# A change to a kernel

A Trainium2 kernel in Tile for eight cores. Each change is traced through the code before it is run; then its result is given, and at the end why.

## The inputs

From the reference program:

~~~python
D_MODEL = 1024
BATCH = 1
SEQ = 256
DEPTH = 1
N_ATTN_HEADS = 8
HEAD_DIM = 64
ATTN_WIDTH = N_ATTN_HEADS * HEAD_DIM
ROT_DIM = HEAD_DIM // 4
ROPE_THETA = 500000.0
MOBA_BLOCK = 256
MOBA_TOP_K = 3
Q_CHUNK = 64
SSM_WIDTH = D_MODEL // 2
SSM_GROUP = 16
N_SSM_GROUPS = SSM_WIDTH // SSM_GROUP
SSM_STATE = 64
DT_MIN = 1e-3
DT_MAX = 1e-1
D_FF = 2816
CONV_WIDTH = 3
IN_WIDTH = 3 * ATTN_WIDTH + SSM_WIDTH + 2 * D_MODEL
LN_EPS = 1e-5
DEEPNORM_ALPHA = (2.0 * DEPTH) ** 0.25
DEEPNORM_BETA = (8.0 * DEPTH) ** -0.25
NEG_INF = -1e30
kernel_name = 'moba_s5_gated_hybrid_deepnorm_block'
~~~

The reference program's inputs, by name, type and shape, before any split over the cores:

~~~text
x: bfloat16 [1, 256, 1024]
w_in: bfloat16 [1, 1024, 4096]
w_attn_proj: bfloat16 [1, 512, 1024]
ssm_a_re: bfloat16 [1, 32, 64]
ssm_a_im: bfloat16 [1, 32, 64]
ssm_log_dt: bfloat16 [1, 32]
ssm_b_re: bfloat16 [1, 32, 64, 16]
ssm_b_im: bfloat16 [1, 32, 64, 16]
ssm_c_re: bfloat16 [1, 32, 16, 64]
ssm_c_im: bfloat16 [1, 32, 16, 64]
ssm_d: bfloat16 [1, 32, 16]
w_glu: bfloat16 [1, 512, 512]
w_ssm_proj: bfloat16 [1, 512, 1024]
w_out: bfloat16 [1, 1024, 1024]
ln1_g: bfloat16 [1, 1024]
ln1_b: bfloat16 [1, 1024]
w_up: bfloat16 [1, 1024, 5632]
conv_w: bfloat16 [1, 3, 5632]
conv_b: bfloat16 [1, 5632]
w_down: bfloat16 [1, 2816, 1024]
ln2_g: bfloat16 [1, 1024]
ln2_b: bfloat16 [1, 1024]
~~~

## The kernel

This version passes the check below. Parts that the changes do not touch are left out, as marked.

~~~python
import math
import ml_dtypes
import numpy as np
from concourse import bass, mybir
AX = ("core_a", "core_b", "hbm")
BF = mybir.dt.bfloat16
F32 = mybir.dt.float32
I32 = mybir.dt.int32
ACT = mybir.ActivationFunctionType
ALU = mybir.AluOpType
XAX = mybir.AxisListType.X
GROUPS = [list(range(8))]
ALPHA = 2.0 ** 0.25
EPS = 1e-5
L = 4
NCH = 256 // L
NKV = L + 1 + NCH
PIECES = [(0, 8), (8, 8), (16, 6)]
TWO_PI = 2.0 * math.pi
PI_SAFE = 3.1415925
C_COS, C_SIN = 0, 64
NCF = 128
def input_shard_spec():
    return {
        "w_attn_proj": (None, None, AX),
# ... lines 26 to 36 left out
    }
def _const_tables():
    cf = np.zeros((128, NCF), np.float32)
    inv = 500000.0 ** (-np.arange(0, 16, 2, dtype=np.float32) / np.float32(16))
# ... lines 41 to 45 left out
    cb = np.zeros((128, 512), np.float32)
# ... lines 47 to 52 left out
def kernel(tc, ins, outs):
    nc = tc.nc
    V, S, G, T, SP = nc.vector, nc.scalar, nc.gpsimd, nc.tensor, nc.sync
    cf_np, cb_np = _const_tables()
    cf_d = nc.inline_tensor(cf_np, name="const_f32")
    cb_d = nc.inline_tensor(cb_np, name="const_bf16")
    ENG = mybir.EngineType
# ... lines 60 to 64 left out
    ):
        def sb(name, shape, dt=BF):
            return P.tile(shape, dt, name=name, tag=name)
        def ptr(name, shape):
            return PT.tile(shape, BF, name=name, tag="pt")
        def pmm(name, shape=(128, 512)):
            return PM.tile(list(shape), F32, name=name, tag="pm")
        def exchange(parts, behind=()):
            with tc.collective(replica_groups=GROUPS, shared_outs=[p[0] for p in parts], sems=len(parts)) as cc:
                incs = [
                    cc.remote_dma_broadcast_einops(o, i, remote_sem=s, repeat=pat, **({"sizes": {"p": 16}} if "j" in pat else {}))
                    for (o, i, pat), s in zip(parts, cc.sems)
                ]
                for tile_ in behind:
                    G.memset(tile_, 0.0)
                for (o, i, pat), s, inc in zip(parts, cc.sems, incs):
                    cc.wait_inc(s, inc, acquire=[o])
        def w_in_rows(ap, h):
            return ap.rearrange("(q j) n -> q j n", j=8)[:, 4 * h:4 * h + 4, :]
        ones = sb("ones", [128, 512])
# ... lines 85 to 94 left out
        V.tensor_tensor_scan(kv[:, L + 1:], stp[:, 0, :], stp[:, 1, :], -float(L), ALU.mult, ALU.add)
        warm = sb("warm", [1, 8], F32)
        xs = sb("xs", [128, 2, 1024])
        ldt = sb("ldt", [128, 2])
        are = sb("are", [128, 2])
        aim = sb("aim", [128, 2])
        bre = sb("bre", [128, 2, 2, 16])
        cri = sb("cri", [64, 2, 64])
        dsk = sb("dsk", [64, 1])
        ldv = ins["ssm_log_dt"][0].rearrange("(t g) -> g t", g=2)
        cb = sb("cb", [128, 512])
        SP.dma_start(out=xs[:, 0, :], in_=ins["x"][0][0:128, :])
        SP.dma_start(out=are[:], in_=ins["ssm_a_re"][0].flatten().rearrange("(t q) -> q t", q=128))
        SP.dma_start(out=xs[:, 1, :], in_=ins["x"][0][128:256, :])
        S.dma_start(out=ldt[0:64, :], in_=ldv[0].partition_broadcast(64))
        S.activation(warm[:, 0:1], ones[0:1, 0:1], ACT.Exp)
        G.dma_start(out=aim[:], in_=ins["ssm_a_im"][0].flatten().rearrange("(t q) -> q t", q=128))
        G.dma_start(out=ldt[64:128, :], in_=ldv[1].partition_broadcast(64))
        G.dma_start(out=cb[:, 0:128], in_=cb_d[:, 0:128])
        cf = sb("cf", [128, NCF], F32)
        G.dma_start(out=cf[:], in_=cf_d[:, :])
        for c, nm in enumerate(("ssm_b_re", "ssm_b_im")):
            S.dma_start(out=bre[:, c], in_=ins[nm][0].rearrange("(t g) p h -> (g p) t h", g=2))
        for c, nm in enumerate(("ssm_c_re", "ssm_c_im")):
            G.dma_start(out=cri[:, c], in_=ins[nm][0].rearrange("g h p -> (g h) p"))
        G.dma_start(out=dsk[:], in_=ins["ssm_d"][0].rearrange("g h -> (g h)").unsqueeze(1))
        G.dma_start(out=cb[:, 128:512], in_=cb_d[:, 128:512])
        wbd = sb("wbd", [128, 2, 2, L, 64])
        G.memset(wbd[:], 0.0)
        cpbd = sb("cpbd", [128, 2, 2, L + 1, 64])
        G.memset(cpbd[:], 0.0)
        gbw = sb("gbw", [128, 2, 352])
        gb_bc = sb("gb_bc", [128, 2, 1024])
        nms = sb("nms", [128, 2, 4, 32])
        ub = sb("ub", [128, 3, 2, 258])
        G.memset(ub[:, :, :, 0:2], 0.0)
        pid = SP.partition_id()
        w_in = ins["w_in"][0]
        wqkv = sb("wqkv", [128, 8, 3, 64])
        wu = sb("wu", [128, 8, 64])
        def load_win(dst, col, n):
            SP.dma_start(out=dst, in_=w_in[:, bass.ds(pid * n + col, n)].rearrange("(q j) n -> q j n", j=8))
        load_win(wqkv[:, :, 0, :], 0, 64)
        load_win(wqkv[:, :, 1, :], 512, 64)
        load_win(wu[:], 1536, 64)
        load_win(wqkv[:, :, 2, :], 1024, 64)
        wg = sb("wg", [128, 8, 2, 128])
        for i in range(2):
            load_win(wg[:, :, i, :], 2048 + 1024 * i, 128)
        wa = sb("wa", [128, 4, 128])
        SP.dma_start(out=wa[:], in_=ins["w_attn_proj"][0].rearrange("(q j) n -> q j n", j=4))
        wglu = sb("wglu", [128, 4, 512])
        SP.dma_start(out=wglu[:], in_=ins["w_glu"][0].rearrange("(q j) n -> q j n", j=4))
        ws = sb("ws", [128, 4, 128])
        SP.dma_start(out=ws[:], in_=ins["w_ssm_proj"][0].rearrange("(q j) n -> q j n", j=4))
        xo = sb("xo", [128, 2, 128])
        SP.dma_start(out=xo[:], in_=ins["x"][0][:, bass.ds(pid * 128, 128)].rearrange("(a p) n -> p a n", p=128))
        wout = sb("wout", [128, 8, 128])
        SP.dma_start(out=wout[:], in_=ins["w_out"][0].rearrange("(q j) n -> q j n", j=8))
        lnc = sb("lnc", [128, 1])
        gb2 = sb("gb2", [128, 2, 8])
        cwr = sb("cwr", [8, 352])
        rows = sb("rows", [128, 3, 128])
        SP.dma_start(out=lnc[:], in_=ins["ln1_g"][0][bass.ds(pid * 128, 128)].unsqueeze(1))
        for i, nm in enumerate(("ln1_g", "ln1_b")):
            SP.dma_start(out=gb2[:, i, :], in_=ins[nm][0].rearrange("(q j) -> q j", j=8))
        for i in range(2):
            SP.dma_start(out=cwr[3 * i:3 * i + 3, :], in_=ins["conv_w"][0][:, bass.ds(pid * 352 + 2816 * i, 352)])
            SP.dma_start(out=cwr[6 + i:7 + i, :], in_=ins["conv_b"][:, bass.ds(pid * 352 + 2816 * i, 352)])
        wup = sb("wup", [128, 8, 2, 352])
        wdn = [sb("wdn%d" % t, [128, J, 128]) for t, (j0, J) in enumerate(PIECES)]
        wdv = ins["w_down"][0].rearrange("(r f) n -> r f n", r=8)
        def load_up(i, h):
            SP.dma_start(
                out=wup[:, 4 * h:4 * h + 4, i, :],
                in_=w_in_rows(ins["w_up"][0][:, bass.ds(pid * 352 + 2816 * i, 352)], h),
            )
        ident = cb[:, 0:128]
        mask = cb[:, 128:256]
        cosv = cf[:, C_COS:C_COS + 64].rearrange("p (a i r) -> p a i r", a=2, i=2)
        sinv = cf[:, C_SIN:C_SIN + 64].rearrange("p (a i r) -> p a i r", a=2, i=2)
        pf = pmm("pf")
        def keep_clock(n):
            for _ in range(n):
                T.matmul(pf[:], lhsT=ones[:, 0:128], rhs=ones[:], start=True, stop=True)
        keep_clock(5)
        dt_t = sb("dt_t", [128, 2], F32)
        S.activation(dt_t[:], ldt[:], ACT.Exp)
        den = sb("den", [128, 4, 2], F32)
        th = sb("th", [128, 2], F32)
        ar = sb("ar", [128, 2], F32)
        V.tensor_mul(ar[:], are[:], dt_t[:])
        V.tensor_mul(th[:], aim[:], dt_t[:])
        magk = sb("magk", [128, 2, L + 1], F32)
        V.tensor_mul(magk[:], kv[:, 0:L + 1].unsqueeze(1).to_broadcast([128, 2, L + 1]), ar[:].unsqueeze(2).to_broadcast([128, 2, L + 1]))
        angt = sb("angt", [128, 2, NKV], F32)
        V.tensor_mul(angt[:], kv.unsqueeze(1).to_broadcast([128, 2, NKV]), th[:].unsqueeze(2).to_broadcast([128, 2, NKV]))
        mag = sb("mag", [128, 2, L + 1], F32)
        S.activation(mag[:], magk[:], ACT.Exp)
        S.activation(warm[:, 1:2], mag[0:1, 0, 0:1], ACT.Sin)
        qi = sb("qi", [128, 2, NKV], I32)
# ... lines 196 to 203 left out
        V.reciprocal(den[:, 3], den[:, 2])
        xT = sb("xT", [128, 2, 8, 128])
        xsv = xs[:].rearrange("p a (q j) -> p a j q", j=8)
        def x_transpose(a):
            ptx = ptr("pxt", [128, 8, 128])
            for j in range(8):
                T.transpose(ptx[:, j, :], xsv[:, a, j, :], ident)
            return ptx
        ptx0 = x_transpose(0)
        rr1 = sb("rr1", [128, 2, NKV], F32)
        V.scalar_tensor_tensor(rr1[:], sarg[:, 0], -1.0, sarg[:, 0], ALU.mult, ALU.max)
        V.tensor_scalar(sarg[:, 1], rr1[:], -1.0, math.pi / 2, ALU.mult, ALU.add)
        V.tensor_copy(xT[:, 0], ptx0[:])
        ptx1 = x_transpose(1)
        keep_clock(3)
        cri2 = sb("cri2", [64, 2, 2, 64])
        V.tensor_copy(cri2[:], cri[:].unsqueeze(2).to_broadcast([64, 2, 2, 64]))
        sc = sb("sc", [128, 2, 2, NKV], F32)
        S.activation(sc[:], sarg[:], ACT.Sin)
        S.copy(xT[:, 1], ptx1[:])
        pw = sb("pw", [128, 2, 2, L + 1], F32)
        V.tensor_mul(pw[:, 0], mag[:], sc[:, 1, :, 0:L + 1])
        V.tensor_mul(pw[:, 1], mag[:], sc[:, 0, :, 0:L + 1])
        S.activation(warm[:, 2:3], sc[0:1, 0, 0, 0:1], ACT.Exp)
        nn = sb("nn", [128, 2, 2], F32)
        V.tensor_scalar(nn[:, 0], pw[:, 0, :, 1], -1.0, None, ALU.add)
        V.tensor_copy(nn[:, 1], pw[:, 1, :, 1])
        zz = sb("zz", [128, 2, 2, 2], F32)
        V.tensor_mul(zz[:, 0], nn[:], are[:].unsqueeze(1).to_broadcast([128, 2, 2]))
        V.tensor_mul(zz[:, 1], nn[:], aim[:].unsqueeze(1).to_broadcast([128, 2, 2]))
        z0 = sb("z0", [128, 2, 2], F32)
        V.tensor_add(z0[:, 0], zz[:, 0, 0], zz[:, 1, 1])
# ... lines 236 to 246 left out
        sh = [128, 2, L, 16]
        def pb(c):
            return pz[:, c].unsqueeze(3).to_broadcast(sh)
        def bbc(c):
            return bre[:, c].unsqueeze(2).to_broadcast(sh)
        pq = pmm("pq", (128, 2, 2, 64))
        for a in range(2):
            for j in range(8):
                T.matmul(pq[:, a], lhsT=xT[:, a, j, :], rhs=wqkv[:, j, 0:2, :], start=j == 0, stop=j == 7)
        pct = ptr("pct", [128, 2, 64])
        for c in range(2):
            T.transpose(pct[:, c, :], cri2[:, c], cb[0:64, 0:64])
        cTc = sb("cTc", [128, 2, 2, 16])
        for t in range(2):
            for g2 in range(2):
                g = 2 * t + g2
                S.copy(cTc[64 * g2:64 * g2 + 64, :, t, :], pct[64 * g2:64 * g2 + 64, :, 16 * g:16 * g + 16])
        qk = sb("qk", [128, 2, 2, 64])
        rot = sb("rot", [128, 2, 2, 2, 16], F32)
        pu = pmm("pu", (64, 256))
        for j in range(8):
            T.matmul(pu[:], lhsT=wu[:, j, :], rhs=xT[:, :, j, :], start=j == 0, stop=j == 7)
        uT = sb("uT", [128, 256])
        G.tensor_mul(w4[:, 2], pb(0), bbc(1))
        V.tensor_mul(w4[:, 0], pb(0), bbc(0))
        V.tensor_mul(w4[:, 1], pb(1), bbc(1))
        V.tensor_mul(w4[:, 3], pb(1), bbc(0))
        V.tensor_sub(wk[:, :, 0], w4[:, 0], w4[:, 1])
        V.scalar_tensor_tensor(wk[:, :, 1], w4[:, 2], -1.0, w4[:, 3], ALU.mult, ALU.subtract)
        S.copy(qk[:, :, :, 16:64], pq[:, :, :, 16:64])
        V.tensor_mul(rot[:, 0], pq[:, :, :, 0:16], cosv)
        V.tensor_mul(rot[:, 1], pq[:, :, :, 0:16], sinv)
        for t in range(2):
            for g2 in range(2):
                g = 2 * t + g2
                o_, i_ = wbd[64 * g2:64 * g2 + 64, t, :, :, 16 * g:16 * g + 16], wk[64 * g2:64 * g2 + 64, t]
                if t == 0:
                    V.tensor_copy(o_, i_)
                else:
                    S.copy(o_, i_)
        V.tensor_sub(qk[:, :, :, 0:8], rot[:, 0, :, :, 0:8], rot[:, 1, :, :, 8:16])
        V.tensor_add(qk[:, :, :, 8:16], rot[:, 1, :, :, 0:8], rot[:, 0, :, :, 8:16])
        S.copy(uT[0:64, :], pu[:])
        S.copy(uT[64:128, 1:256], pu[:, 0:255])
        dgd = sb("dgd", [64, 64])
        G.tensor_mul(dgd[:], cb[0:64, 0:64], dsk[:, 0:1].to_broadcast([64, 64]))
        cp4 = sb("cp4", [128, 4, 2, L + 1, 16], F32)
        cpc = sb("cpc", [128, 2, 2, L + 1, 16])
        shc = [128, 2, L + 1, 16]
        for n, (c, d) in enumerate(((0, 0), (1, 1), (0, 1), (1, 0))):
            G.tensor_mul(cp4[:, n], cTc[:, c].unsqueeze(2).to_broadcast(shc), pw[:, d].unsqueeze(3).to_broadcast(shc))
        G.tensor_sub(cpc[:, 0], cp4[:, 0], cp4[:, 1])
        G.tensor_add(cpc[:, 1], cp4[:, 2], cp4[:, 3])
        for t in range(2):
            for g2 in range(2):
                g = 2 * t + g2
                G.tensor_copy(cpbd[64 * g2:64 * g2 + 64, :, t, :, 16 * g:16 * g + 16], cpc[64 * g2:64 * g2 + 64, :, t])
        d0 = sb("d0", [128, 2, 2, NCH], F32)
        for c in range(2):
            G.tensor_copy(d0[:, c], mag[:, :, L:L + 1].to_broadcast([128, 2, NCH]))
        G.memset(d0[:, :, :, 0:1], 0.0)
        for w in (gbw, nms):
            G.memset(w[:], 0.0)
        pqt = ptr("pqt", [64, 2, 256])
        for i in range(2):
            for a in range(2):
                T.transpose(pqt[:, i, a * 128:(a + 1) * 128], qk[:, a, i, :], ident)
        qkT = sb("qkT", [64, 2, 256])
        V.tensor_copy(qkT[:], pqt[:])
        pwt = [ptr("pwt", [128, 2, 2, 128]), PM.tile([128, 2, 2, 128], BF, name="pwt1", tag="pm")]
        wT = sb("wT", [128, 2, 2, 2, 128])
        for t in range(2):
            for c in range(2):
                for m in range(L // 2):
                    T.transpose(pwt[t][:, c, m, :], wbd[:, t, c, 2 * m:2 * m + 2, :], ident)
        V.tensor_copy(wT[:, 0], pwt[0][:])
        S.copy(wT[:, 1], pwt[1][:])
        pS = [pmm("pS", (128, 256)) for a in range(2)]
        T.matmul(pS[0][:, 0:128], lhsT=ident, rhs=mask, start=True, stop=False)
        T.matmul(pS[0][:, 0:128], lhsT=qkT[:, 0, 0:128], rhs=qkT[:, 1, 0:128], start=False, stop=True)
        T.matmul(pS[1][:], lhsT=qkT[:, 0, 128:256], rhs=qkT[:, 1, :], start=True, stop=False)
        T.matmul(pS[1][:, 128:256], lhsT=ident, rhs=mask, start=False, stop=True)
        mx = sb("mx", [128, 2], F32)
        nmx = sb("nmx", [128, 2], F32)
        V.reduce_max(mx[:, 0:1], pS[0][:, 0:128], XAX)
        V.reduce_max(mx[:, 1:2], pS[1][:], XAX)
        V.tensor_scalar(nmx[:], mx[:], -0.125, None, ALU.mult)
        pr = sb("pr", [128, 2, 256])
        sm = sb("sm", [128, 2], F32)
        S.activation(pr[:, 0, 0:128], pS[0][:, 0:128], ACT.Exp, bias=nmx[:, 0:1], scale=0.125, accum_out=sm[:, 0:1])
        S.activation(pr[:, 1, :], pS[1][:], ACT.Exp, bias=nmx[:, 1:2], scale=0.125, accum_out=sm[:, 1:2])
        pe = pmm("pe", (128, 2, 2, NCH))
        uTv = uT[:].rearrange("p (j s) -> p s j", s=L)
        for c in range(2):
            for t in range(2):
                for m in range(L // 2):
                    T.matmul(pe[:, c, t, :], lhsT=wT[:, t, c, m, :], rhs=uTv[:, L - 1 - 2 * m, :], start=m == 0, stop=m == L // 2 - 1)
        cos4 = sc[:, 1, :, L + 1:].unsqueeze(1).to_broadcast([128, 2, 2, NCH])
        sin4 = sc[:, 0, :, L + 1:].unsqueeze(1).to_broadcast([128, 2, 2, NCH])
        mm1 = sb("mm1", [128, 2, 2, NCH], F32)
        mm2 = sb("mm2", [128, 2, 2, NCH], F32)
        V.tensor_mul(mm1[:], pe[:], cos4)
        V.tensor_mul(mm2[:], pe[:], sin4)
        ff = sb("ff", [128, 2, 2, NCH], F32)
        V.tensor_sub(ff[:, 0], mm1[:, 0], mm2[:, 1])
        V.tensor_add(ff[:, 1], mm1[:, 1], mm2[:, 0])
        gg = sb("gg", [128, 2, 2, NCH], F32)
        V.tensor_tensor_scan(
            gg[:].rearrange("p a b c -> p (a b c)"), d0[:].rearrange("p a b c -> p (a b c)"),
            ff[:].rearrange("p a b c -> p (a b c)"), 0.0, ALU.mult, ALU.add,
        )
        rs = sb("rs", [128, 2], F32)
        V.reciprocal(rs[:], sm[:])
        pn = sb("pn", [128, 2, 256])
        V.tensor_scalar(pn[:, 0, 0:128], pr[:, 0, 0:128], rs[:, 0:1], None, ALU.mult)
        V.tensor_scalar(pn[:, 1, :], pr[:, 1, :], rs[:, 1:2], None, ALU.mult)
        pv = pmm("pv", (128, 2, 64))
        for a in range(2):
            for j in range(8):
                T.matmul(pv[:, a], lhsT=xT[:, a, j, :], rhs=wqkv[:, j, 2, :], start=j == 0, stop=j == 7)
        vt = sb("vt", [128, 2, 64])
        S.copy(vt[:], pv[:])
        S.activation(warm[:, 3:4], sm[0:1, 1:2], ACT.Gelu_apprx_tanh)
        pg = [pmm("pg", (128, 256)) for i in range(2)]
        def gate_proj(i, j0=0, j1=8):
            for j in range(j0, j1):
                T.matmul(pg[i][:], lhsT=wg[:, j, i, :], rhs=xT[:, :, j, :], start=j == 0, stop=j == 7)
        gate_proj(0)
        gate_proj(1, 0, 2)
        ppt = ptr("ppt", [128, 3, 128])
        T.transpose(ppt[:, 0, :], pn[:, 0, 0:128], ident)
        T.transpose(ppt[:, 1, :], pn[:, 1, 0:128], ident)
        T.transpose(ppt[:, 2, :], pn[:, 1, 128:256], ident)
        pnT = sb("pnT", [128, 3, 128])
        S.copy(pnT[:], ppt[:])
        pk = pmm("pk", (64, L, 64))
        for k in range(L):
            n = 0
            for t in range(2):
                for c in range(2):
                    T.matmul(pk[:, k, :], lhsT=wbd[:, t, c, k, :], rhs=cpbd[:, c, t, 0, :], start=n == 0, stop=n == 3)
                    n += 1
        kT = sb("kT", [64, L, 64])
        S.copy(kT[:], pk[:])
        mm3 = sb("mm3", [128, 2, 2, NCH], F32)
        mm4 = sb("mm4", [128, 2, 2, NCH], F32)
        V.tensor_mul(mm3[:], gg[:], cos4)
        V.tensor_mul(mm4[:], gg[:], sin4)
        hh = sb("hh", [128, 2, 2, NCH])
        V.tensor_add(hh[:, 0], mm3[:, 0], mm4[:, 1])
        V.tensor_sub(hh[:, 1], mm3[:, 1], mm4[:, 0])
        pa = pmm("pa", (64, 256))
        T.matmul(pa[:, 0:128], lhsT=vt[:, 0, :], rhs=pnT[:, 0, :], start=True, stop=True)
        T.matmul(pa[:, 128:256], lhsT=vt[:, 0, :], rhs=pnT[:, 1, :], start=True, stop=False)
        T.matmul(pa[:, 128:256], lhsT=vt[:, 1, :], rhs=pnT[:, 2, :], start=False, stop=True)
        aT = sb("aT", [64, 256])
        S.copy(aT[:], pa[:])
        py = pmm("py", (64, NCH, L))
        uTj = uT[0:64, :].rearrange("p (j s) -> p j s", s=L)
        T.matmul(py[:], lhsT=dgd[:], rhs=uTj, start=True, stop=False)
        for k in range(L):
            T.matmul(py[:, :, k:L], lhsT=kT[:, k, :], rhs=uTj[:, :, 0:L - k], start=False, stop=False)
        n = 0
        for s in range(L):
            for c in range(2):
                for t in range(2):
                    n += 1
                    T.matmul(py[:, 1:NCH, s], lhsT=cpbd[:, c, t, s + 1, :], rhs=hh[:, c, t, 0:NCH - 1], start=False, stop=n == 4 * L)
        yT = sb("yT", [64, 2, 128])
        for a in range(2):
            S.activation(yT[:, a, :], py[:].rearrange("p j s -> p (j s)")[:, a * 128:(a + 1) * 128], ACT.Gelu_apprx_tanh)
        ag = sb("ag", [128, 4, 256])
        yg = sb("yg", [128, 2, 4, 128])
        P4 = "R (p j) f -> S (R p) j f"
        exchange([(ag[:], aT[:], P4), (yg[:, 0], yT[:, 0, :], P4), (yg[:, 1], yT[:, 1, :], P4)], behind=[wup[0:1, 0:1, 0, 0:1]])
        load_up(0, 0)
        load_up(0, 1)
        load_up(1, 0)
        load_up(1, 1)
        gate_proj(1, 2, 8)
        tg = sb("tg", [128, 2, 256], F32)
        ga = sb("ga", [128, 2, 256], F32)
        for i, c in ((0, 0.5), (1, 0.25)):
            S.activation(tg[:, i], pg[i][:], ACT.Tanh, scale=0.5)
            V.tensor_scalar(ga[:, i], tg[:, i], c, c, ALU.mult, ALU.add)
        lncf = sb("lncf", [128, 1], F32)
        V.tensor_copy(lncf[:], lnc[:])
        identf = sb("identf", [128, 128], F32)
        V.tensor_copy(identf[:], ident)
        pA = pmm("pA", (128, 256))
        for j in range(4):
            T.matmul(pA[:], lhsT=wa[:, j, :], rhs=ag[:, j, :], start=j == 0, stop=j == 3)
# ... lines 439 to 443 left out
        pzs = [pmm("pz", (128, 2, 128)) for ii in range(4)]
        def glu_half(ii, a):
            for j in range(4):
                T.matmul(pzs[ii][:, a, :], lhsT=wgluv[:, j, ii, :], rhs=yg[:, a, j, :], start=j == 0, stop=j == 3)
        def glu(ii, a=slice(0, 2)):
            S.activation(tz[:, ii, a], pzs[ii][:, a], ACT.Tanh, scale=0.5)
            V.tensor_mul(s2[:, ii, a], tz[:, ii, a], yg[:, a, ii, :])
        pSs = [pmm("pSs", (128, 128)) for a in range(2)]
        def s_proj(m, j, a, start, stop):
            T.matmul(pSs[a][:], lhsT=ws[:, j, :], rhs=m, start=start, stop=stop)
        for ii, a in ((0, 0), (1, 0), (0, 1), (1, 1), (2, 0), (2, 1), (3, 0), (3, 1)):
# ... lines 455 to 477 left out
        for t, (j0, J) in enumerate(PIECES):
            M = 16 * J
            T.transpose(pcw[0:M, t, :], cwr[:, 16 * j0:16 * (j0 + J)], cb[0:8, 0:8])
        V.tensor_copy(cw[:, 0:2, :], pcw[:, 0:2, :])
        V.tensor_copy(cw[0:96, 2, :], pcw[0:96, 2, :])
        px = [pmm("px", (128, 128)) for a in range(2)]
        for a in range(2):
            for i in range(2):
                T.matmul(px[a][:], lhsT=xo[:, a, :], rhs=cb[:, 256 + 128 * i:384 + 128 * i], start=i == 0, stop=False)
        pgb = pmm("pgb", (128, 352))
        def gb_up(j0, j1):
            for j in range(j0, j1):
                for i in range(2):
                    r = 64 * i + 32 * (j % 2)
                    T.matmul(pgb[r:r + 2, :], lhsT=gb2[:, :, j], rhs=wup[:, j, i, :], start=j < 2, stop=j >= 6, tile_position=(0, r))
        dgc = sb("dgc", [128, 3, 3, 128])
        for t, (j0, J) in enumerate(PIECES):
            M = 16 * J
            for k in range(3):
                V.tensor_scalar(dgc[0:M, t, k, 0:M], cb[0:M, 0:M], cw[0:M, t, 3 + k:4 + k], None, ALU.mult)
        gb_up(0, 8)
        for r in range(0, 128, 32):
            S.copy(gbw[r:r + 2, r // 64, :], pgb[r:r + 2, :])
        rg = sb("rg", [128, 2, 128])
        rb = sb("rb", [128, 2, 128])
        sq = sb("sq", [128, 2, 128])
        rf = sb("rf", [128, 2, 128], F32)
        for a in range(2):
            for j in range(8):
                T.matmul(px[a][:], lhsT=wout[:, j, :], rhs=mg[:, a, j, :], start=False, stop=j == 7)
            V.tensor_scalar(rg[:, a, :], px[a][:], lncf[:, 0:1], None, ALU.mult)
            V.tensor_copy(rb[:, a, :], px[a][:])
            S.activation(sq[:, a, :], rb[:, a, :], ACT.Square)
        for a in range(2):
            S.copy(rf[:, a, :], px[a][:])
        p1 = pmm("p1", (128, 4))
        for i, m in enumerate((rb, sq)):
            for a in range(2):
# ... lines 516 to 525 left out
        for i, nm in enumerate(("ln1_g", "ln1_b", "ln2_g")):
            SP.dma_start(out=rows[:, i, :], in_=ins[nm][0][bass.ds(pid * 128, 128)].partition_broadcast(128))
        for t, (j0, J) in enumerate(PIECES):
            SP.dma_start(out=wdn[t][:], in_=wdv[:, 16 * j0:16 * (j0 + J), :].rearrange("r (p j) n -> r p (j n)", j=J))
        for i, nm in enumerate(("ln2_g", "ln2_b")):
            SP.dma_start(out=gb_bc[:, i, :], in_=ins[nm][0].partition_broadcast(128))
        def token_stats(tag, sg_t):
            red = sb("red" + tag, [128, 2, 2], F32)
            cst = sb("cst" + tag, [128, 6, 2], F32)
            V.reduce_sum(red[:], sg_t[:].rearrange("p r (s a) -> p s a r", s=2), XAX)
            V.scalar_tensor_tensor(cst[:, 1], red[:, 0], -1.0 / 1024, red[:, 0], ALU.mult, ALU.mult)
            V.tensor_add(cst[:, 2], cst[:, 1], red[:, 1])
            V.tensor_scalar(cst[:, 2], cst[:, 2], 0.0, None, ALU.max)
            S.activation(cst[:, 4], cst[:, 2], ACT.Sqrt, bias=epst[:, 0:1], scale=1.0 / 1024)
            V.tensor_scalar(cst[:, 5], red[:, 0], -1.0 / 1024, None, ALU.mult)
            return red, cst
        order = [(t, i) for t in range(3) for i in (0, 1)]
        pups = {}
        def up_main(n, a, js=range(8)):
            t, i = order[n]
            j0, J = PIECES[t]
            M = 16 * J
            if n not in pups:
                pups[n] = pmm("pup", (128, 2, 128))
            p = pups[n]
            if a is None:
                for j in js:
                    T.matmul(p[0:M], lhsT=wup[:, j, i, 16 * j0:16 * (j0 + J)], rhs=rr[:, :, j, :], start=j == 0, stop=False)
                return
            for j in range(8):
                T.matmul(p[0:M, a, :], lhsT=wup[:, j, i, 16 * j0:16 * (j0 + J)], rhs=rr[:, a, j, :], start=False, stop=False)
        def up_close(n):
            t, i = order[n]
            j0, J = PIECES[t]
            M = 16 * J
            T.matmul(pups[n][0:M], lhsT=gbw[:, i, 16 * j0:16 * (j0 + J)], rhs=rw[:], start=False, stop=True)
            V.tensor_mul(ub[0:M, t, i, 2:258], pups[n][0:M], rstd[0:M, :])
        gls = {}
        def conv_gate(t):
            M = 16 * PIECES[t][1]
            pc = pmm("pc", (128, 256))
            for k in range(3):
                T.matmul(pc[0:M, :], lhsT=dgc[0:M, t, k, 0:M], rhs=ub[0:M, t, 1, k:k + 256], start=k == 0, stop=k == 2)
            gls[t] = sb("gl%d" % t, [128, 256])
            S.activation(gls[t][0:M, :], pc[0:M, :], ACT.Gelu_apprx_tanh, bias=cw[0:M, t, 7:8])
        ats = {}
        cvs = {}
        def conv_tap(t):
            M = 16 * PIECES[t][1]
            cv = cvs[t] = sb("cv%d" % t, [128, 2, 256])
            S.activation(cv[0:M, 0], ub[0:M, t, 0, 2:258], ACT.Identity, bias=cw[0:M, t, 6:7], scale=cw[0:M, t, 2:3])
        def conv_val(t):
            M = 16 * PIECES[t][1]
            cv = cvs[t]
            ats[t] = sb("at%d" % t, [128, 256])
            V.scalar_tensor_tensor(cv[0:M, 1], ub[0:M, t, 0, 1:257], cw[0:M, t, 1:2], cv[0:M, 0], ALU.mult, ALU.add)
            V.scalar_tensor_tensor(cv[0:M, 0], ub[0:M, t, 0, 0:256], cw[0:M, t, 0:1], cv[0:M, 1], ALU.mult, ALU.add)
        def conv_out(t, ta=slice(0, 256)):
            M = 16 * PIECES[t][1]
            V.tensor_mul(ats[t][0:M, ta], cvs[t][0:M, 0, ta], gls[t][0:M, ta])
        red, cst = token_stats("a", sg)
        rep4 = [128, 2, 4, 1]
        V.tensor_copy(nms[:, :, :, 0:1], cst[:, 5].unsqueeze(2).unsqueeze(3).to_broadcast(rep4))
        V.tensor_scalar(cst[:, 0], red[:, 0], 1.0 / 1024, None, ALU.mult)
        V.reciprocal(cst[:, 3], cst[:, 4])
        V.tensor_copy(nms[:, :, :, 1:2], cst[:, 4].unsqueeze(2).unsqueeze(3).to_broadcast(rep4))
        S.activation(warm[:, 5:6], cst[0:1, 4, 0:1], ACT.Gelu_apprx_tanh)
        for n in range(2):
            pups[n] = pmm("pup", (128, 2, 128))
            T.matmul(pups[n][:], lhsT=zrow[:, 0:128], rhs=zrow[:], start=True, stop=False)
        up_main(0, 0)
        up_main(1, 0)
        up_main(0, 1)
        prw = ptr("prw", [128, 256])
        for a in range(2):
            T.transpose(prw[:, a * 128:(a + 1) * 128], nms[:, a], ident)
        rw = sb("rw", [128, 256])
        V.tensor_copy(rw[:], prw[:])
        pbc = PT.tile([128, 256], F32, name="pbc", tag="pt")
        for a in range(2):
            T.transpose(pbc[:, a * 128:(a + 1) * 128], cst[:, 3, a:a + 1].to_broadcast([128, 128]), identf[:])
        rstd = sb("rstd", [128, 256], F32)
        S.copy(rstd[:], pbc[:])
        up_main(1, 1)
        up_main(2, None, range(0, 5))
        up_close(0)
        conv_tap(0)
        up_close(1)
        up_main(2, None, range(5, 8))
        up_close(2)
        conv_val(0)
        up_main(3, None, range(0, 2))
        conv_gate(0)
        conv_tap(1)
        up_main(3, None, range(2, 8))
        conv_out(0)
        up_close(3)
        conv_val(1)
        up_main(4, None, range(0, 4))
        conv_gate(1)
        up_main(4, None, range(4, 8))
        up_close(4)
        conv_tap(2)
# ... lines 629 to 639 left out
        with tc.collective(replica_groups=GROUPS, shared_outs=[a_[:] for a_, _ in sends], sems=4) as cc:
            incs = []
            def take(n):
                cc.wait_inc(cc.sems[n], incs[n], acquire=[sends[n][0][:]])
            for n, (dst, src) in enumerate(sends):
# ... lines 645 to 647 left out
            for n in range(1, 4):
                take(n)
        def act(t, j, a):
            return ac2[a][:, j, :] if t == 2 else acts[t][:, j, a * 128:(a + 1) * 128]
        prt = pmm("prt", (128, 2, 128))
# ... lines 653 to 660 left out
        for t, (j0, J) in enumerate(PIECES):
# ... lines 662 to 676 left out
        PT2 = "R p f -> S p R f"
        exchange([(sg2[:], st2[:], PT2)] + [(rr2[:, a], r2g[:, a, :], PT2) for a in range(2)])
        keep_clock(4)
        po = [[pmm("po") for n in range(2)] for a in range(2)]
        dgs = sb("dgs", [128, 3, 2, 128])
        def po_add(a, n, lhsT, rhs, start, stop):
            T.matmul(po[a][n][:], lhsT=lhsT, rhs=rhs, start=start, stop=stop)
        def diag(i, a, col):
            V.tensor_scalar(dgs[:, i, a, :], ident, col, None, ALU.mult)
        for a in range(2):
            po_add(a, 1, ident, gb_bc[:, 1, 512:1024], True, False)
        red2, cst2 = token_stats("b", sg2)
        for a in range(2):
            diag(0, a, cst2[:, 5, a:a + 1])
        V.reciprocal(cst2[:, 3], cst2[:, 4])
        V.tensor_mul(cst2[:, 0], cst2[:, 5], cst2[:, 3])
        for a in range(2):
            diag(1, a, cst2[:, 4, a:a + 1])
            diag(2, a, cst2[:, 0, a:a + 1])
        ob = sb("ob", [128, 2, 1024])
        po_add(0, 0, ident, rr2[:, 0, 0:4, :], True, False)
        po_add(0, 0, dgs[:, 0, 0, :], gb_bc[:, 0, 0:512], False, False)
        for a in range(2):
            po_add(a, 0, dgs[:, 1, a, :], gb_bc[:, 1, 0:512], False, True)
            S.activation(ob[:, a, 0:512], po[a][0][:], ACT.Copy, scale=cst2[:, 3, a:a + 1])
            po_add(a, 1, dgs[:, 2, a, :], gb_bc[:, 0, 512:1024], False, True)
            V.scalar_tensor_tensor(
                ob[:, a, 512:1024].rearrange("p (r f) -> p r f", r=4), rr2[:, a, 4:8, :], cst2[:, 3, a:a + 1],
                po[a][1][:].rearrange("p (r f) -> p r f", r=4), ALU.mult, ALU.add,
            )
            if a == 0:
                po_add(1, 0, ident, rr2[:, 1, 0:4, :], True, False)
                po_add(1, 0, dgs[:, 0, 1, :], gb_bc[:, 0, 0:512], False, False)
            for n in range(2):
# ... lines 711 to 713 left out
~~~

## The check

Each version is built for the chip and then run in the instruction-level simulator with its race detector on. The run must end, and the outputs must be finite and agree with the reference within bounds. A version can fail by a data race, a semaphore race, a deadlock, NaN or inf, wrong values, a read of memory that it has not written, or a refusal by the build. The simulator fills memory that was never written with NaN and refuses most reads of bytes that still belong to an earlier tile. Tile gives a tile its slot at its first write; tiles of one tag take their slots in the order in which the code first writes them, while other ready work may be reordered; a deadlock over slots is found when the kernel is built. The race detector takes semaphore waits and drains, with what follows from them, as order. Queue order serves between TensorE's matmuls and transposes, except in the row-tile case below; on another engine it does not order a compute instruction's write after an earlier compute instruction's read, whatever the distance. It also counts as data races, when nothing orders them, two engines on one PSUM bank and 32-partition quadrant, reads included; two matmuls from different row tiles of one tiling mode into one bank and quadrant; and two Pool instructions in which different Q7 cores both read or both write the same 16 partitions, the cores being counted from each operand's start partition. A wait on an engine's compute instruction covers its earlier compute instructions. Most reads of SBUF or PSUM bytes last written under another tensor's name are refused, padding included.

## Change 1, to the kernel above

~~~diff
--- before.py
+++ after.py
@@ -107,10 +107,10 @@
         SP.dma_start(out=are[:], in_=ins["ssm_a_re"][0].flatten().rearrange("(t q) -> q t", q=128))
         SP.dma_start(out=xs[:, 1, :], in_=ins["x"][0][128:256, :])
         S.dma_start(out=ldt[0:64, :], in_=ldv[0].partition_broadcast(64))
+        S.dma_start(out=cb[:, 0:128], in_=cb_d[:, 0:128])
         S.activation(warm[:, 0:1], ones[0:1, 0:1], ACT.Exp)
         G.dma_start(out=aim[:], in_=ins["ssm_a_im"][0].flatten().rearrange("(t q) -> q t", q=128))
         G.dma_start(out=ldt[64:128, :], in_=ldv[1].partition_broadcast(64))
-        G.dma_start(out=cb[:, 0:128], in_=cb_d[:, 0:128])
         cf = sb("cf", [128, NCF], F32)
         G.dma_start(out=cf[:], in_=cf_d[:, :])
         for c, nm in enumerate(("ssm_b_re", "ssm_b_im")):
@@ -121,6 +121,10 @@
         G.dma_start(out=cb[:, 128:512], in_=cb_d[:, 128:512])
         wbd = sb("wbd", [128, 2, 2, L, 64])
         G.memset(wbd[:], 0.0)
+        cri2 = sb("cri2", [64, 2, 2, 64])
+        G.tensor_copy(cri2[:], cri[:].unsqueeze(2).to_broadcast([64, 2, 2, 64]))
+        gb2 = sb("gb2", [128, 8, 32])
+        G.memset(gb2[:], 0.0)
         cpbd = sb("cpbd", [128, 2, 2, L + 1, 64])
         G.memset(cpbd[:], 0.0)
         gbw = sb("gbw", [128, 2, 352])
@@ -151,24 +155,25 @@
         SP.dma_start(out=xo[:], in_=ins["x"][0][:, bass.ds(pid * 128, 128)].rearrange("(a p) n -> p a n", p=128))
         wout = sb("wout", [128, 8, 128])
         SP.dma_start(out=wout[:], in_=ins["w_out"][0].rearrange("(q j) n -> q j n", j=8))
-        lnc = sb("lnc", [128, 1])
-        gb2 = sb("gb2", [128, 2, 8])
-        cwr = sb("cwr", [8, 352])
-        rows = sb("rows", [128, 3, 128])
-        SP.dma_start(out=lnc[:], in_=ins["ln1_g"][0][bass.ds(pid * 128, 128)].unsqueeze(1))
-        for i, nm in enumerate(("ln1_g", "ln1_b")):
-            SP.dma_start(out=gb2[:, i, :], in_=ins[nm][0].rearrange("(q j) -> q j", j=8))
-        for i in range(2):
-            SP.dma_start(out=cwr[3 * i:3 * i + 3, :], in_=ins["conv_w"][0][:, bass.ds(pid * 352 + 2816 * i, 352)])
-            SP.dma_start(out=cwr[6 + i:7 + i, :], in_=ins["conv_b"][:, bass.ds(pid * 352 + 2816 * i, 352)])
         wup = sb("wup", [128, 8, 2, 352])
-        wdn = [sb("wdn%d" % t, [128, J, 128]) for t, (j0, J) in enumerate(PIECES)]
-        wdv = ins["w_down"][0].rearrange("(r f) n -> r f n", r=8)
         def load_up(i, h):
             SP.dma_start(
                 out=wup[:, 4 * h:4 * h + 4, i, :],
                 in_=w_in_rows(ins["w_up"][0][:, bass.ds(pid * 352 + 2816 * i, 352)], h),
             )
+        load_up(0, 0)
+        load_up(0, 1)
+        lnc = sb("lnc", [128, 1])
+        cwr = sb("cwr", [8, 352])
+        rows = sb("rows", [128, 3, 128])
+        SP.dma_start(out=lnc[:], in_=ins["ln1_g"][0][bass.ds(pid * 128, 128)].unsqueeze(1))
+        for i, nm in enumerate(("ln1_g", "ln1_b")):
+            SP.dma_start(out=gb2[:, :, i], in_=ins[nm][0].rearrange("(q j) -> q j", j=8))
+        for i in range(2):
+            SP.dma_start(out=cwr[3 * i:3 * i + 3, :], in_=ins["conv_w"][0][:, bass.ds(pid * 352 + 2816 * i, 352)])
+            SP.dma_start(out=cwr[6 + i:7 + i, :], in_=ins["conv_b"][:, bass.ds(pid * 352 + 2816 * i, 352)])
+        wdn = [sb("wdn%d" % t, [128, J, 128]) for t, (j0, J) in enumerate(PIECES)]
+        wdv = ins["w_down"][0].rearrange("(r f) n -> r f n", r=8)
         ident = cb[:, 0:128]
         mask = cb[:, 128:256]
         cosv = cf[:, C_COS:C_COS + 64].rearrange("p (a i r) -> p a i r", a=2, i=2)
@@ -177,7 +182,7 @@
         def keep_clock(n):
             for _ in range(n):
                 T.matmul(pf[:], lhsT=ones[:, 0:128], rhs=ones[:], start=True, stop=True)
-        keep_clock(5)
+        keep_clock(9)
         dt_t = sb("dt_t", [128, 2], F32)
         S.activation(dt_t[:], ldt[:], ACT.Exp)
         den = sb("den", [128, 4, 2], F32)
@@ -215,9 +220,7 @@
         V.tensor_scalar(sarg[:, 1], rr1[:], -1.0, math.pi / 2, ALU.mult, ALU.add)
         V.tensor_copy(xT[:, 0], ptx0[:])
         ptx1 = x_transpose(1)
-        keep_clock(3)
-        cri2 = sb("cri2", [64, 2, 2, 64])
-        V.tensor_copy(cri2[:], cri[:].unsqueeze(2).to_broadcast([64, 2, 2, 64]))
+        keep_clock(1)
         sc = sb("sc", [128, 2, 2, NKV], F32)
         S.activation(sc[:], sarg[:], ACT.Sin)
         S.copy(xT[:, 1], ptx1[:])
@@ -256,11 +259,6 @@
         pct = ptr("pct", [128, 2, 64])
         for c in range(2):
             T.transpose(pct[:, c, :], cri2[:, c], cb[0:64, 0:64])
-        cTc = sb("cTc", [128, 2, 2, 16])
-        for t in range(2):
-            for g2 in range(2):
-                g = 2 * t + g2
-                S.copy(cTc[64 * g2:64 * g2 + 64, :, t, :], pct[64 * g2:64 * g2 + 64, :, 16 * g:16 * g + 16])
         qk = sb("qk", [128, 2, 2, 64])
         rot = sb("rot", [128, 2, 2, 2, 16], F32)
         pu = pmm("pu", (64, 256))
@@ -273,9 +271,6 @@
         V.tensor_mul(w4[:, 3], pb(1), bbc(0))
         V.tensor_sub(wk[:, :, 0], w4[:, 0], w4[:, 1])
         V.scalar_tensor_tensor(wk[:, :, 1], w4[:, 2], -1.0, w4[:, 3], ALU.mult, ALU.subtract)
-        S.copy(qk[:, :, :, 16:64], pq[:, :, :, 16:64])
-        V.tensor_mul(rot[:, 0], pq[:, :, :, 0:16], cosv)
-        V.tensor_mul(rot[:, 1], pq[:, :, :, 0:16], sinv)
         for t in range(2):
             for g2 in range(2):
                 g = 2 * t + g2
@@ -286,6 +281,14 @@
                     S.copy(o_, i_)
         V.tensor_sub(qk[:, :, :, 0:8], rot[:, 0, :, :, 0:8], rot[:, 1, :, :, 8:16])
         V.tensor_add(qk[:, :, :, 8:16], rot[:, 1, :, :, 0:8], rot[:, 0, :, :, 8:16])
+        V.tensor_mul(rot[:, 0], pq[:, :, :, 0:16], cosv)
+        V.tensor_mul(rot[:, 1], pq[:, :, :, 0:16], sinv)
+        S.copy(qk[:, :, :, 16:64], pq[:, :, :, 16:64])
+        cTc = sb("cTc", [128, 2, 2, 16])
+        for t in range(2):
+            for g2 in range(2):
+                g = 2 * t + g2
+                S.copy(cTc[64 * g2:64 * g2 + 64, :, t, :], pct[64 * g2:64 * g2 + 64, :, 16 * g:16 * g + 16])
         S.copy(uT[0:64, :], pu[:])
         S.copy(uT[64:128, 1:256], pu[:, 0:255])
         dgd = sb("dgd", [64, 64])
@@ -312,7 +315,7 @@
             for a in range(2):
                 T.transpose(pqt[:, i, a * 128:(a + 1) * 128], qk[:, a, i, :], ident)
         qkT = sb("qkT", [64, 2, 256])
-        V.tensor_copy(qkT[:], pqt[:])
+        S.copy(qkT[:], pqt[:])
         pwt = [ptr("pwt", [128, 2, 2, 128]), PM.tile([128, 2, 2, 128], BF, name="pwt1", tag="pm")]
         wT = sb("wT", [128, 2, 2, 2, 128])
         for t in range(2):
@@ -328,13 +331,6 @@
         T.matmul(pS[1][:, 128:256], lhsT=ident, rhs=mask, start=False, stop=True)
         mx = sb("mx", [128, 2], F32)
         nmx = sb("nmx", [128, 2], F32)
-        V.reduce_max(mx[:, 0:1], pS[0][:, 0:128], XAX)
-        V.reduce_max(mx[:, 1:2], pS[1][:], XAX)
-        V.tensor_scalar(nmx[:], mx[:], -0.125, None, ALU.mult)
-        pr = sb("pr", [128, 2, 256])
-        sm = sb("sm", [128, 2], F32)
-        S.activation(pr[:, 0, 0:128], pS[0][:, 0:128], ACT.Exp, bias=nmx[:, 0:1], scale=0.125, accum_out=sm[:, 0:1])
-        S.activation(pr[:, 1, :], pS[1][:], ACT.Exp, bias=nmx[:, 1:2], scale=0.125, accum_out=sm[:, 1:2])
         pe = pmm("pe", (128, 2, 2, NCH))
         uTv = uT[:].rearrange("p (j s) -> p s j", s=L)
         for c in range(2):
@@ -347,38 +343,27 @@
         mm2 = sb("mm2", [128, 2, 2, NCH], F32)
         V.tensor_mul(mm1[:], pe[:], cos4)
         V.tensor_mul(mm2[:], pe[:], sin4)
+        V.reduce_max(mx[:, 0:1], pS[0][:, 0:128], XAX)
         ff = sb("ff", [128, 2, 2, NCH], F32)
         V.tensor_sub(ff[:, 0], mm1[:, 0], mm2[:, 1])
         V.tensor_add(ff[:, 1], mm1[:, 1], mm2[:, 0])
+        V.reduce_max(mx[:, 1:2], pS[1][:], XAX)
+        V.tensor_scalar(nmx[:], mx[:], -0.125, None, ALU.mult)
+        pr = sb("pr", [128, 2, 256])
+        sm = sb("sm", [128, 2], F32)
+        S.activation(pr[:, 0, 0:128], pS[0][:, 0:128], ACT.Exp, bias=nmx[:, 0:1], scale=0.125, accum_out=sm[:, 0:1])
+        S.activation(pr[:, 1, :], pS[1][:], ACT.Exp, bias=nmx[:, 1:2], scale=0.125, accum_out=sm[:, 1:2])
         gg = sb("gg", [128, 2, 2, NCH], F32)
         V.tensor_tensor_scan(
             gg[:].rearrange("p a b c -> p (a b c)"), d0[:].rearrange("p a b c -> p (a b c)"),
             ff[:].rearrange("p a b c -> p (a b c)"), 0.0, ALU.mult, ALU.add,
         )
-        rs = sb("rs", [128, 2], F32)
-        V.reciprocal(rs[:], sm[:])
-        pn = sb("pn", [128, 2, 256])
-        V.tensor_scalar(pn[:, 0, 0:128], pr[:, 0, 0:128], rs[:, 0:1], None, ALU.mult)
-        V.tensor_scalar(pn[:, 1, :], pr[:, 1, :], rs[:, 1:2], None, ALU.mult)
         pv = pmm("pv", (128, 2, 64))
         for a in range(2):
             for j in range(8):
                 T.matmul(pv[:, a], lhsT=xT[:, a, j, :], rhs=wqkv[:, j, 2, :], start=j == 0, stop=j == 7)
         vt = sb("vt", [128, 2, 64])
         S.copy(vt[:], pv[:])
-        S.activation(warm[:, 3:4], sm[0:1, 1:2], ACT.Gelu_apprx_tanh)
-        pg = [pmm("pg", (128, 256)) for i in range(2)]
-        def gate_proj(i, j0=0, j1=8):
-            for j in range(j0, j1):
-                T.matmul(pg[i][:], lhsT=wg[:, j, i, :], rhs=xT[:, :, j, :], start=j == 0, stop=j == 7)
-        gate_proj(0)
-        gate_proj(1, 0, 2)
-        ppt = ptr("ppt", [128, 3, 128])
-        T.transpose(ppt[:, 0, :], pn[:, 0, 0:128], ident)
-        T.transpose(ppt[:, 1, :], pn[:, 1, 0:128], ident)
-        T.transpose(ppt[:, 2, :], pn[:, 1, 128:256], ident)
-        pnT = sb("pnT", [128, 3, 128])
-        S.copy(pnT[:], ppt[:])
         pk = pmm("pk", (64, L, 64))
         for k in range(L):
             n = 0
@@ -388,6 +373,29 @@
                     n += 1
         kT = sb("kT", [64, L, 64])
         S.copy(kT[:], pk[:])
+        S.activation(warm[:, 3:4], sm[0:1, 1:2], ACT.Gelu_apprx_tanh)
+        rs = sb("rs", [128, 2], F32)
+        V.reciprocal(rs[:], sm[:])
+        pn = sb("pn", [128, 2, 256])
+        S.activation(pn[:, 0, 0:128], pr[:, 0, 0:128], ACT.Copy, scale=rs[:, 0:1])
+        S.activation(pn[:, 1, :], pr[:, 1, :], ACT.Copy, scale=rs[:, 1:2])
+        pg = [pmm("pg", (128, 256)) for i in range(2)]
+        def gate_proj(i, j0=0, j1=8):
+            for j in range(j0, j1):
+                T.matmul(pg[i][:], lhsT=wg[:, j, i, :], rhs=xT[:, :, j, :], start=j == 0, stop=j == 7)
+        gate_proj(0)
+        gate_proj(1, 0, 2)
+        py = pmm("py", (64, NCH, L))
+        uTj = uT[0:64, :].rearrange("p (j s) -> p j s", s=L)
+        T.matmul(py[:], lhsT=dgd[:], rhs=uTj, start=True, stop=False)
+        for k in range(L):
+            T.matmul(py[:, :, k:L], lhsT=kT[:, k, :], rhs=uTj[:, :, 0:L - k], start=False, stop=False)
+        ppt = ptr("ppt", [128, 3, 128])
+        T.transpose(ppt[:, 0, :], pn[:, 0, 0:128], ident)
+        T.transpose(ppt[:, 1, :], pn[:, 1, 0:128], ident)
+        T.transpose(ppt[:, 2, :], pn[:, 1, 128:256], ident)
+        pnT = sb("pnT", [128, 3, 128])
+        S.copy(pnT[:], ppt[:])
         mm3 = sb("mm3", [128, 2, 2, NCH], F32)
         mm4 = sb("mm4", [128, 2, 2, NCH], F32)
         V.tensor_mul(mm3[:], gg[:], cos4)
@@ -401,11 +409,6 @@
         T.matmul(pa[:, 128:256], lhsT=vt[:, 1, :], rhs=pnT[:, 2, :], start=False, stop=True)
         aT = sb("aT", [64, 256])
         S.copy(aT[:], pa[:])
-        py = pmm("py", (64, NCH, L))
-        uTj = uT[0:64, :].rearrange("p (j s) -> p j s", s=L)
-        T.matmul(py[:], lhsT=dgd[:], rhs=uTj, start=True, stop=False)
-        for k in range(L):
-            T.matmul(py[:, :, k:L], lhsT=kT[:, k, :], rhs=uTj[:, :, 0:L - k], start=False, stop=False)
         n = 0
         for s in range(L):
             for c in range(2):
@@ -418,9 +421,7 @@
         ag = sb("ag", [128, 4, 256])
         yg = sb("yg", [128, 2, 4, 128])
         P4 = "R (p j) f -> S (R p) j f"
-        exchange([(ag[:], aT[:], P4), (yg[:, 0], yT[:, 0, :], P4), (yg[:, 1], yT[:, 1, :], P4)], behind=[wup[0:1, 0:1, 0, 0:1]])
-        load_up(0, 0)
-        load_up(0, 1)
+        exchange([(ag[:], aT[:], P4), (yg[:, 0], yT[:, 0, :], P4), (yg[:, 1], yT[:, 1, :], P4)], behind=[wup[0:1, 0:1, 1, 0:1]])
         load_up(1, 0)
         load_up(1, 1)
         gate_proj(1, 2, 8)
@@ -489,15 +490,13 @@
             for j in range(j0, j1):
                 for i in range(2):
                     r = 64 * i + 32 * (j % 2)
-                    T.matmul(pgb[r:r + 2, :], lhsT=gb2[:, :, j], rhs=wup[:, j, i, :], start=j < 2, stop=j >= 6, tile_position=(0, r))
+                    T.matmul(pgb[r:r + 32, :], lhsT=gb2[:, j, :], rhs=wup[:, j, i, :], start=j < 2, stop=j >= 6, tile_position=(0, r))
         dgc = sb("dgc", [128, 3, 3, 128])
         for t, (j0, J) in enumerate(PIECES):
             M = 16 * J
             for k in range(3):
                 V.tensor_scalar(dgc[0:M, t, k, 0:M], cb[0:M, 0:M], cw[0:M, t, 3 + k:4 + k], None, ALU.mult)
         gb_up(0, 8)
-        for r in range(0, 128, 32):
-            S.copy(gbw[r:r + 2, r // 64, :], pgb[r:r + 2, :])
         rg = sb("rg", [128, 2, 128])
         rb = sb("rb", [128, 2, 128])
         sq = sb("sq", [128, 2, 128])
@@ -589,6 +588,8 @@
         V.tensor_scalar(cst[:, 0], red[:, 0], 1.0 / 1024, None, ALU.mult)
         V.reciprocal(cst[:, 3], cst[:, 4])
         V.tensor_copy(nms[:, :, :, 1:2], cst[:, 4].unsqueeze(2).unsqueeze(3).to_broadcast(rep4))
+        for i in range(2):
+            S.copy(gbw[64 * i:64 * i + 64, i, :], pgb[64 * i:64 * i + 64, :])
         S.activation(warm[:, 5:6], cst[0:1, 4, 0:1], ACT.Gelu_apprx_tanh)
         for n in range(2):
             pups[n] = pmm("pup", (128, 2, 128))
@@ -596,6 +597,7 @@
         up_main(0, 0)
         up_main(1, 0)
         up_main(0, 1)
+        up_main(1, 1)
         prw = ptr("prw", [128, 256])
         for a in range(2):
             T.transpose(prw[:, a * 128:(a + 1) * 128], nms[:, a], ident)
@@ -605,13 +607,12 @@
         for a in range(2):
             T.transpose(pbc[:, a * 128:(a + 1) * 128], cst[:, 3, a:a + 1].to_broadcast([128, 128]), identf[:])
         rstd = sb("rstd", [128, 256], F32)
-        S.copy(rstd[:], pbc[:])
-        up_main(1, 1)
-        up_main(2, None, range(0, 5))
+        V.tensor_copy(rstd[:], pbc[:])
+        up_main(2, None, range(0, 2))
         up_close(0)
         conv_tap(0)
         up_close(1)
-        up_main(2, None, range(5, 8))
+        up_main(2, None, range(2, 8))
         up_close(2)
         conv_val(0)
         up_main(3, None, range(0, 2))
@@ -688,11 +689,12 @@
         red2, cst2 = token_stats("b", sg2)
         for a in range(2):
             diag(0, a, cst2[:, 5, a:a + 1])
+        diag(1, 0, cst2[:, 4, 0:1])
         V.reciprocal(cst2[:, 3], cst2[:, 4])
         V.tensor_mul(cst2[:, 0], cst2[:, 5], cst2[:, 3])
-        for a in range(2):
-            diag(1, a, cst2[:, 4, a:a + 1])
-            diag(2, a, cst2[:, 0, a:a + 1])
+        diag(2, 0, cst2[:, 0, 0:1])
+        diag(1, 1, cst2[:, 4, 1:2])
+        diag(2, 1, cst2[:, 0, 1:2])
         ob = sb("ob", [128, 2, 1024])
         po_add(0, 0, ident, rr2[:, 0, 0:4, :], True, False)
         po_add(0, 0, dgs[:, 0, 0, :], gb_bc[:, 0, 0:512], False, False)
~~~

### Trace

1. Hunks in order, with what each alters.
   - Constant load: the `cb[:, 0:128]` DMA moves from the Pool queue to the Activation queue.
   - Pool set-up: `cri2` is now filled by `G.tensor_copy`; `gb2` becomes `[128, 8, 32]` and is memset to zero.
   - Loads: `load_up(0, 0)` and `load_up(0, 1)` move up; the `gb2`, `cwr`, `lnc` loads move after them, and `gb2` is filled at `[:, :, i]`.
   - `keep_clock` counts become 9 and 1; the Vector `cri2` copy goes.
   - The four `cTc` copies move down past the `wbd` loop.
   - The `qk[..., 16:64]` copy and the two multiplications into `rot` are removed from before the `wbd` loop and added after the `tensor_sub` and `tensor_add` into `qk`.
   - `qkT` is evacuated by ScalarE; the softmax maxima and exponentials move after `pe`.
   - `rs`, `pn`, the warm Gelu, `pg`, and part of `py` move; `pn` becomes two ScalarE copies with a scale.
   - The `behind` memset names `wup[..., 1, ...]`; two loads leave that place.
   - `pgb` receives 32 rows per matmul; the `gbw` copies become two of 64 partitions and move later.
   - `up_main(1, 1)`, the split of `up_main(2, ...)`, the `rstd` engine and the order of the `dgs` diagonals change.

2. The `cb` load. The writer is still one DMA into `cb[:, 0:128]`, issued before `ident` is used by `x_transpose`. Its range is disjoint from `cb[:, 128:512]`. Tile derives the wait for the transposes from the tile access, so the issuing queue alters time only.

3. `cri2` on Pool. Does its source exist at that point? `G.dma_start(out=cri[:, c], ...)` for c = 0 and 1 stands above `G.tensor_copy(cri2[:], ...)`, so both halves of `cri` have writers. Input and output start at partition 0 and lie in SBUF, which GpSimd can reach. The readers, `T.transpose(pct[:, c, :], cri2[:, c], ...)`, come later and use the same name. This is sound.

4. `gb2`. The memset covers 128 × 8 × 32 elements. The two DMAs then write columns 0 and 1 of each 32, and Tile orders them after the memset as a write after a write. `lhsT=gb2[:, j, :]` is `[128, 32]`, all written. The growth is from 32 to 512 bytes per partition, which is small.

5. `pgb`. For j = 0, i = 0 the row is r = 0; j = 1, i = 0 gives 32; j = 0, i = 1 gives 64; j = 1, i = 1 gives 96. Each matmul fills exactly one quadrant, `pgb[r:r + 32, :]`, 352 fp32 columns (1408 bytes of a 2048-byte bank). `start=j < 2` is set once per quadrant, and the Trainium skill says `first_mm` clears bits per bank and written quadrant, so the four groups do not erase one another. All four share row position 0 and differ in column tile only, so no two row tiles meet in one bank.

6. `gbw`. The copies read `pgb[0:64]` and `pgb[64:128]`. Are rows 2 to 31 of a quadrant written? They are now, with zero products from the zero columns of `gb2`. `gbw` therefore holds the same values as before: two data rows per quadrant and zeros. The reader is `up_close`, which follows. The bank of `pgb` is held longer, past `p1` and past omitted lines 516 to 525; the number of `pm` slots is in omitted lines 60 to 64. The copies precede the first `pup` in code, so no `pup` is a condition for them.

7. The `rot` move. The code after the change reads, in this order on VectorE:
   `rot = sb("rot", [128, 2, 2, 2, 16], F32)`
   `V.tensor_sub(qk[:, :, :, 0:8], rot[:, 0, :, :, 0:8], rot[:, 1, :, :, 8:16])`
   `V.tensor_add(qk[:, :, :, 8:16], rot[:, 1, :, :, 0:8], rot[:, 0, :, :, 8:16])`
   `V.tensor_mul(rot[:, 0], pq[:, :, :, 0:16], cosv)`
   `V.tensor_mul(rot[:, 1], pq[:, :, :, 0:16], sinv)`.
   Does any earlier line write `rot`? Between its creation and the subtraction stand the `pu` matmuls, the multiplications into `w4`, the operations on `wk` and the copies into `wbd`. None has `rot` as its output, and `sb` gives it a tag of its own, so no other tile supplies the bytes under that name. The first writers were the two removed multiplications.
   Could the scheduler place the multiplications first? Dependencies follow the order of the code: a write of `rot` that comes later than a read of it is held behind that read. A reordering that put the product first would break this edge. The subtraction thus has no producer.

8. The consequence of step 7, by ranges. `rot[:, 0]` and `rot[:, 1]` are 64 fp32 elements per partition in all 128 partitions. The subtraction takes 2 × 2 × 8 elements from each half, none ever written. If the read were let through, NaN fill would enter `qk[..., 0:16]`, then `pqt`, `qkT`, `pS` and the softmax. The bytes are first unwritten at the subtraction itself, ahead of any output or any matmul on them.

9. The other moves on ScalarE. `cTc` still precedes the `cp4` products that read it, and `pct` still precedes `pqt` in the `pt` tag. `S.copy(qk[..., 16:64], ...)` precedes the `pqt` transposes. ScalarE can read the PSUM tile `pqt`, and `qkT` is in SBUF. These close.

10. Softmax and `pn`. `mx`, `nmx`, `pr`, `sm` are each written before use; `rs` comes from `sm` after both exponentials. `S.activation(..., ACT.Copy, scale=rs[:, 0:1])` has a `[128, 1]` scale pointer, a form the last block of the kernel also uses and the Trainium skill lists as legal. `pn[:, 0, 128:256]` stays unwritten and unread.

11. `py` now starts before `pa`. It needs `dgd`, `uT` and `kT`; `kT` is copied from `pk` above it. Its later matmuls keep `start=False` in its own bank. The first-write order of the tag becomes `pk`, `pg`, `pg`, `py`, `pa`, and the copy that frees `pk` needs none of them.

12. `wup`. The first two `load_up` calls fill i = 0, and the memset inside the exchange touches i = 1, which `load_up(1, 0)` overwrites afterwards. The moved `up_main(1, 1)` follows `up_main(1, 0)`, and columns of j from 0 to 1 and from 2 to 7 cover `up_main(2, ...)` once each. The `dgs` entries are all written before their `po_add` readers; `cst2[:, 0]` is written ahead of `diag(2, 0, ...)`.

13. Weighing. Steps 2 to 6 and 9 to 12 show nothing certain; the held `pgb` slot cannot be counted from the printed lines. Step 7 is independent of timing and of every omitted line: `rot` is read by two VectorE instructions before its only writers. The forecast is a refusal for a read of memory never written, with NaN further on as the alternative face of the same fault.

Verdict before the run: it reads memory that it has not written, or goes out of bounds (chance of passing: 2 in 100).

### Result

The version read memory that it had not written, or went out of bounds.

~~~text
concourse.bass_interp.WorkerFailure: Worker process crashed during simulation: 1 (exit code 1), 2 (exit code 1), 3 (exit code 1), 4 (exit code 1), 5 (exit code 1), 6 (exit code 1), 7 (exit code 1), 8 (exit code 1)
Worker 1 raised RuntimeError: Attempt to read data for sbuf tensor rot_298 (id: 67) accessed memory that's uninitialized
(The other workers' errors are in this exception's `raised`, and on stderr.)
~~~

## Trying a fix

Step 7 found it: `rot_298` (id 67), in Worker 1's message, is `rot`, which the `tensor_sub` into `qk` reads before any write. The repair must put both products ahead of both readers; exchanging the pairs keeps the products after the `wbd` loop.

~~~diff
--- before.py
+++ after.py
@@ -280,8 +280,8 @@
                 else:
                     S.copy(o_, i_)
+        V.tensor_mul(rot[:, 0], pq[:, :, :, 0:16], cosv)
+        V.tensor_mul(rot[:, 1], pq[:, :, :, 0:16], sinv)
         V.tensor_sub(qk[:, :, :, 0:8], rot[:, 0, :, :, 0:8], rot[:, 1, :, :, 8:16])
         V.tensor_add(qk[:, :, :, 8:16], rot[:, 1, :, :, 0:8], rot[:, 0, :, :, 8:16])
-        V.tensor_mul(rot[:, 0], pq[:, :, :, 0:16], cosv)
-        V.tensor_mul(rot[:, 1], pq[:, :, :, 0:16], sinv)
         S.copy(qk[:, :, :, 16:64], pq[:, :, :, 16:64])
         cTc = sb("cTc", [128, 2, 2, 16])
~~~

The two products cover all of `rot` before the subtraction and addition read it, and both `qk` ranges are written before the `pqt` transposes. No tile or byte is added, and the failing version already passed the build with its longer hold on `pgb`. What remains is a fault later in the run that the early stop hid, such as in the quadrant-wide `pgb` path; the printed lines show none. Chance of passing: 88 in 100.

The patched version passed the check.

The run confirms that the refused read of `rot` is gone and that no later fault was hidden behind it in the simulator; the patched version was not run on a chip. The patch cures the fault with the order that the data need, and gives up no other part of the change: both products stay below the `wbd` loop. The other hunks passed together, and none was tested alone.

## Why change 1 failed

The rule comes from the check: most reads, these two of `rot` on VectorE included, must have an earlier write of those bytes. Tile takes dependencies in code order, so a write that stands after a read becomes one that waits for it, not its producer. Before the change, the two products stood above the `wbd` loop and so ahead of both readers. On a chip (not run) the failing order would form `qk[:, :, :, 0:16]` from whatever SBUF held.

The trace in hindsight. The forecast was right. Step 7 decided it: it looked through the instructions between the creation of `rot` and the subtraction, found no writer, and ruled out a reordering that would place the products first. Step 8's ranges hold: 2 × 2 × 8 = 32 elements read from each half of 64.

Step 6 left the slot count of the held `pgb` to omitted lines. The patched version keeps that placement and passes, so the doubt is settled for the build and the simulator.

To carry over. When a change moves instructions past others, on whatever engines, check for each tile that they read or write that every read still has, above it in the code, the write that should supply its bytes, since Tile takes the dependencies in that order.
